# A change to a kernel

A Trainium2 kernel in Tile. Each change is traced through the code before it is run; then its result is given, and at the end why.

## The inputs

From the reference program:

~~~python
D_MODEL = 1024
BATCH = 1
SEQ = 1024
DEPTH = 2
GRID_W = 64
CTX_LEN = 256
N_ATT_HEADS = 4
ATT_HEAD_DIM = 64
ATT_V_DIM = 2 * ATT_HEAD_DIM
QK_WIDTH = N_ATT_HEADS * 2 * ATT_HEAD_DIM
ATT_WIDTH = N_ATT_HEADS * ATT_V_DIM
CONV_WIDTH = D_MODEL // 4
CONV_WIDTH_K = 3
FOURIER_WIDTH = D_MODEL // 4
FOURIER_GROUPS = 4
FOURIER_GROUP_DIM = FOURIER_WIDTH // FOURIER_GROUPS
MIX_WIDTH = ATT_WIDTH + CONV_WIDTH + FOURIER_WIDTH
IN_WIDTH = 2 * QK_WIDTH + ATT_WIDTH + 3 * CONV_WIDTH + FOURIER_WIDTH
SPLITS = (QK_WIDTH, 2 * QK_WIDTH, 2 * QK_WIDTH + ATT_WIDTH,
          2 * QK_WIDTH + ATT_WIDTH + CONV_WIDTH,
          2 * QK_WIDTH + ATT_WIDTH + 2 * CONV_WIDTH,
          2 * QK_WIDTH + ATT_WIDTH + 3 * CONV_WIDTH)
D_FF = 4 * D_MODEL
Q_BLOCK = 128
ROPE_BASE = 10000.0
LN_EPS = 1e-5
RMS_EPS = 1e-5
DEEPNORM_ALPHA = (2 * DEPTH) ** 0.25
DEEPNORM_BETA = (8 * DEPTH) ** -0.25
kernel_name = "hymba_diffattn_conv_fnet_deepnorm_trunk"
def setup_inputs(seed: int = 0) -> dict:
    key = jax.random.key(seed)
    ks = jax.random.split(key, 20)
    f32 = jnp.float32
    D = D_MODEL
    x = jax.random.normal(ks[0], (BATCH, SEQ, D), f32)
    c = jax.random.normal(ks[1], (BATCH, D), f32)
    ctx = jax.random.normal(ks[2], (BATCH, CTX_LEN, D), f32)
    c_ctx = jax.random.normal(ks[3], (D,), f32)
    w_mod = jax.random.normal(ks[4], (DEPTH, D, 6 * D), f32) * D ** -0.5
    b_mod = jax.random.normal(ks[5], (DEPTH, 6 * D), f32) * 0.02
    col_scale = jnp.ones((IN_WIDTH,), f32).at[2 * QK_WIDTH:2 * QK_WIDTH + ATT_WIDTH].set(DEEPNORM_BETA)
    w_in = jax.random.normal(ks[6], (DEPTH, D, IN_WIDTH), f32) * D ** -0.5 * col_scale
    diff_lambda = jax.random.normal(ks[7], (DEPTH, 4, ATT_HEAD_DIM), f32) * 0.1
    subln_w = 1.0 + 0.02 * jax.random.normal(ks[8], (DEPTH, ATT_V_DIM), f32)
    conv_w = jax.random.normal(ks[9], (DEPTH, CONV_WIDTH_K, CONV_WIDTH), f32) * CONV_WIDTH_K ** -0.5
    conv_b = jax.random.normal(ks[10], (DEPTH, CONV_WIDTH), f32) * 0.02
    w_out = jax.random.normal(ks[11], (DEPTH, MIX_WIDTH, D), f32) * MIX_WIDTH ** -0.5 * DEEPNORM_BETA
    ln1_g = 1.0 + 0.02 * jax.random.normal(ks[12], (DEPTH, D), f32)
    ln1_b = 0.02 * jax.random.normal(ks[13], (DEPTH, D), f32)
    w_up = jax.random.normal(ks[14], (DEPTH, D, D_FF), f32) * D ** -0.5 * DEEPNORM_BETA
    w_down = jax.random.normal(ks[15], (DEPTH, D_FF, D), f32) * D_FF ** -0.5 * DEEPNORM_BETA
    ln2_g = 1.0 + 0.02 * jax.random.normal(ks[16], (DEPTH, D), f32)
    ln2_b = 0.02 * jax.random.normal(ks[17], (DEPTH, D), f32)
    return {"x": x, "c": c, "ctx": ctx, "c_ctx": c_ctx, "w_mod": w_mod, "b_mod": b_mod,
            "w_in": w_in, "diff_lambda": diff_lambda, "subln_w": subln_w, "conv_w": conv_w,
            "conv_b": conv_b, "w_out": w_out, "ln1_g": ln1_g, "ln1_b": ln1_b, "w_up": w_up,
            "w_down": w_down, "ln2_g": ln2_g, "ln2_b": ln2_b}
def setup_inputs(seed=0):
    import zlib
    import numpy as np
    out = dict(_drawn_inputs(seed))
    spreads = {}
    factors = {'b_mod': 2.808, 'diff_lambda': 3.539, 'subln_w': 8.0, 'conv_b': 8.0}
    for name, (base, spread) in spreads.items():
        noise = np.random.default_rng([zlib.crc32(name.encode()), seed]).standard_normal(out[name].shape)
        drawn = base * np.exp(spread * noise) if base else spread * noise
        out[name] = __import__('jax').numpy.asarray(drawn.astype(out[name].dtype))
    for name, factor in factors.items():
        out[name] = (out[name] * factor).astype(out[name].dtype)
    return out
~~~

## The kernel

This version passes the check below. Parts that the changes do not touch are left out, as marked.

~~~python
import math
import numpy as np
import concourse.bacc as bacc
import concourse.bass as bass
import concourse.tile as tile
from concourse import mybir
from concourse.bass_utils import run_bass_kernel_spmd
F32 = mybir.dt.float32
F32R = mybir.dt.float32r
AF = mybir.ActivationFunctionType
ALU = mybir.AluOpType
AX = mybir.AxisListType
PSUM = bass.MemoryType.PSUM
DRAM = bass.MemoryType.DRAM
D = 1024
SEQ = 1024
CTX = 256
TOK = SEQ + CTX
DEPTH = 2
NH = 4
FF = 4096
KT = D // 128
NFF = FF // 128
ALPHA = (2 * DEPTH) ** 0.25
SCALE = 64 ** -0.5
LN_EPS = 1e-5
RMS_EPS = 1e-5
Q0, K0, U0, GB0, GC0, FB0 = 0, 4, 8, 10, 12, 14
REST = [(0, 2), (0, 3), (0, 4), (0, 5), (1, 0), (1, 1), (1, 2), (1, 3), (1, 4), (1, 5)]
NREST0 = 3
# ... lines 31 to 37 stand in the diff
PREK = 5
BGS = 3
FILL = 2
MANA = None
LAG = 3
HLOAD = (4, 1)
VLOAD = (2, 0)
SLICES = (3, 5, 8)
SQ = 'scalar'
def host_layout(a):
    a = {k: np.asarray(v) for k, v in a.items()}
# ... lines 49 to 102 left out
def chunks(n):
    out = []
    c = 0
    while c < n:
        out.append((c, min(512, n - c)))
        c += 512
    return out
class Prog:
    def __init__(self, nc, tc, a, out, pools):
        self.nc, self.tc, self.a, self.out = nc, tc, a, out
        self.cp, self.sp, self.pp, self.dp = pools
        self.n = 0
        self.wsrc, self.wrdy = [], []
        self.WQ = 2
# ... lines 117 to 122 stand in the diff
    def s5(self, dt=F32, shape=(128, 1280)):
        return self.sp.tile(list(shape), dt, tag="s5", bufs=self.N5, name=self.nm("a"))
    def s4(self, dt=F32, shape=(128, 1024)):
        return self.sp.tile(list(shape), dt, tag="s4", bufs=self.N4, name=self.nm("b"))
    def sm(self, shape, dt=F32, bufs=4, tag=None):
        tag = tag or "sm" + "x".join(map(str, shape))
        return self.cp.tile(list(shape), dt, tag=tag, bufs=bufs, name=self.nm("c"))
    def cst(self, shape, dt=F32):
        n = self.nm("k")
        return self.cp.tile(list(shape), dt, tag=n, bufs=1, name=n)
    def p3(self):
        t = self.pp.tile([128, 3, 512], F32, tag="p3", bufs=2, name=self.nm("p"))
        return t.rearrange("p a b -> p (a b)")
    def p1(self):
        return self.pp.tile([128, 512], F32, tag="p1", bufs=2, name=self.nm("q"))
    def dr(self, shape, dt=F32):
        n = self.nm("d")
        return self.dp.tile(list(shape), dt, tag=n, bufs=1, name=n)
    def load(self, dst, src):
        if dst.dtype == F32R:
            dst = dst.bitcast(F32)
        self.last_load = self.nc.sync.dma_start(dst, src).ins
    def store(self, dst, src):
        if src.dtype == F32R:
            src = src.bitcast(F32)
        self.sq.dma_start(dst, src)
    def lo(self, out, x, hi, eng=None):
        (eng or self.nc.vector).tensor_tensor(out, x, hi, op=ALU.subtract)
    def mm3(self, out, lh, ll, rh, rl, start, stop):
        mm = self.nc.tensor.matmul
        mm(out, lh, rh, start=start, stop=False)
        mm(out, lh, rl, start=False, stop=False)
        mm(out, ll, rh, start=False, stop=stop)
    def wq_push(self, src, shape, los=None):
        self.wsrc.append((src, shape, los))
    def wq_fill(self, depth):
        while self.wsrc and len(self.wrdy) < depth:
            src, shape, los = self.wsrc.pop(0)
            self.wrdy.append(self.wblock(src, shape, los=los))
    def wget(self):
        self.wq_fill(1)
        return self.wrdy.pop(0)
    def run_bg(self, n):
        while n > 0 and self.bg:
            try:
                n -= next(self.bg[0])
            except StopIteration:
                self.bg.pop(0)
    def flush_bg(self):
# ... lines 172 to 178 stand in the diff
        self.load(c, self.a["cT"])
        self.one = self.cst([128, 2])
        nc.vector.memset(self.one, 1.0)
        self.mhalf = self.cst([128, 10])
        nc.vector.memset(self.mhalf, -0.5)
        self.sT = self.cst([128, KT, 2])
        nc.scalar.activation(self.sT, c, AF.Exp, scale=-1.0)
        nc.vector.tensor_scalar(self.sT, self.sT, 1.0, None, op0=ALU.add)
        nc.vector.reciprocal(self.sT, self.sT)
        nc.vector.tensor_tensor(self.sT, self.sT, c, op=ALU.mult)
# ... lines 189 to 191 left out
        self.modc = self.cst([128, 2, 6, 2, KT])
        self.bmc = self.cst([128, 2, 6, KT])
        self.fold4 = self.cst([4, 2])
        self.grow = {}
# ... lines 196 to 202 left out
    def lam(self):
        nc = self.nc
        dl = self.s4(F32, [128, 2, 4, 64])
        self.load(dl.rearrange("p a b c -> p (a b c)"), self.a["dl"].to_broadcast([128, 512]))
        pr = self.s4(F32, [128, 2, 2, 64])
        dv = dl.rearrange("p a (b two) c -> p a b two c", two=2)
        nc.vector.tensor_tensor(pr, dv[:, :, :, 0], dv[:, :, :, 1], op=ALU.mult)
        sm = self.cst([128, 2, 2])
        nc.vector.reduce_sum(sm, pr, axis=AX.X)
        ex = self.cst([128, 2, 2])
        nc.scalar.activation(ex, sm, AF.Exp)
        self.nlam = self.cst([128, 2])
        nc.vector.tensor_tensor(self.nlam, ex[:, :, 1], ex[:, :, 0], op=ALU.subtract)
        for l in range(2):
# ... lines 217 to 267 stand in the diff
        B = self.cst([128, 2, KT])
        for v in vecs:
            nc.vector.tensor_tensor(A[:, v], self.lnc[:, lc, which], self.modc[:, l, ch + 1, v], op=ALU.mult)
            nc.vector.tensor_tensor(B[:, v], self.lnc[:, lc, which + 1], self.modc[:, l, ch + 1, v], op=ALU.mult)
            nc.vector.tensor_tensor(B[:, v], B[:, v], self.modc[:, l, ch, v], op=ALU.add)
        return A, B
    def first_xmod(self):
        nc = self.nc
        X, raw, wm, pm, rs = [], {}, {}, {}, {}
        def loads(k):
            if k < KT:
                raw[k] = [self.s4(F32, [128, 4, 256]) for _ in range(2)] + [self.s5()]
# ... lines 280 to 328 left out
        ps = [self.p3(), self.p3()]
        self.wq_push(self.a["wi"][0, FB0], [128, KT, 128])
        self.wq_push(self.a["wi"][0, FB0 + 1], [128, KT, 128])
        W = []
        for i in range(KT + 2):
# ... lines 334 to 336 left out
            if i == 1:
                W = [self.wget(), self.wget()]
# ... lines 339 to 346 left out
    def wblock(self, src, shape, eng=None, los=None):
        raw = self.s4(F32, shape)
        self.load(raw, src)
        hi = self.s4(F32R, shape)
        lo = (los or self.s4)(F32R, shape)
        self.nc.scalar.copy(hi, raw)
        self.lo(lo, raw, hi, eng)
        return hi, lo
    def proj(self, X, n, bg=0):
        wh, wl = self.wget()
        self.wq_fill(self.WQ)
        ps = self.p3()
        for c, w in chunks(n):
            if bg:
                self.run_bg(1)
            for kt in range(KT):
                xh, xl = X[kt]
# ... lines 364 to 371 stand in the diff
                yield True
                continue
            c, w = g
            for i in range(2):
                if ps[i] is None:
                    ps[i] = self.p3()
                for kt in range(KT):
                    xh, xl = X[kt]
                    self.mm3(ps[i][:, c:c + w], ws[i][0][:, kt], ws[i][1][:, kt], xh[:, c:c + w], xl[:, c:c + w],
                             kt == 0, kt == KT - 1)
                    if kt % per == per - 1:
                        yield False
        self.ready = ps
# ... lines 385 to 396 left out
        hi = self.s5(F32R)
        lo = self.s5(F32R)
# ... lines 399 to 405 left out
    def vproj(self, X, l, pair):
# ... lines 407 to 409 left out
        for t in range(TOK // 128):
            ps = self.p1()
            sl = slice(128 * t, 128 * t + 128)
# ... lines 413 to 429 left out
        hi = self.s5(F32R)
        lo = self.s5(F32R)
# ... lines 432 to 436 left out
        ps = self.proj(X, n)
# ... lines 438 to 441 left out
        ps = self.proj(X, n)
# ... lines 443 to 454 left out
        ps = self.proj(X, n)
# ... lines 456 to 500 left out
        raw = self.s4(F32, [128, 3, 256])
# ... lines 502 to 505 left out
        cs = []
# ... lines 507 to 546 left out
    def in_proj(self, X, l, PS=None):
# ... lines 548 to 567 left out
        self.WQ = WQ
# ... lines 569 to 572 left out
        self.bg = [self.mod_rest(i) for i in (range(NREST0) if l == 0 else ())]
# ... lines 574 to 578 left out
        st = {}
# ... lines 580 to 610 left out
    def head_load(self, h, l):
# ... lines 612 to 615 left out
        for p in range(2):
# ... lines 617 to 624 left out
            Q.append(q)
            K.append(k)
        return Q, K
    def att_S(self, h, qb, keys, p):
        nc = self.nc
        Q, K = self.heads[h]
        k0 = 128 * keys[0]
        nkey = 128 * len(keys)
        qs = slice(128 * qb, 128 * qb + 128)
        ps = self.p3()
        for c, w in chunks(nkey):
# ... lines 636 to 642 stand in the diff
        e = self.s5()
        self.nc.scalar.activation(e[:, :nkey], ps[:, :nkey], AF.Exp, bias=mx, accum_out=s)
# ... lines 645 to 651 stand in the diff
        nc.gpsimd.tensor_tensor(E[0][:, :nkey], E[1][:, :nkey], E[0][:, :nkey], op=ALU.add)
    def att_T(self, nk, E, aT, b, g):
        nc = self.nc
        w = min(4, nk - 4 * g)
        pt = self.p1().rearrange("p (a q) -> p a q", q=128)
        for i in range(w):
            c = 128 * (4 * g + i)
            nc.tensor.transpose(pt[:, i], E[0][:, c:c + 128], self.ident)
        yield
        bs = slice(128 * b, 128 * b + 128)
# ... lines 662 to 670 left out
        for i, kt in enumerate(keys):
# ... lines 672 to 676 left out
    def att_stat(self, n, oT, sums, m):
# ... lines 678 to 682 left out
        ps = self.p1()
# ... lines 684 to 686 left out
        pv = ps[:, 0:2 * nb].rearrange("p (t two) -> p t two", two=2)[:, :, 0]
# ... lines 688 to 710 left out
        hi = self.s5(F32R)
        lo = self.s5(F32R)
# ... lines 713 to 721 left out
        for _ in self.att_stat(n, oT, sums, m):
            pass
        hi, lo = self.last
# ... lines 725 to 739 left out
    def attention_steps(self, l):
        jobs = []
# ... lines 742 to 748 left out
        st = {}
        tails = []
# ... lines 751 to 769 left out
        for i in range(N + LAG + 1):
            T, L = [], []
            k = i - LAG
            if 0 <= k < N:
                kh, kqb, kkeys, kb, _, klast = jobs[k]
# ... lines 775 to 777 left out
                E = st[k][0]
                T = [self.att_T(nk, E, st["aT", kh, kqb], kb, g) for g in range((nk + 3) // 4)]
            def t(g):
                if g < len(T):
                    next(T[g])
            def c(g):
                if g < len(T):
                    next(T[g], None)
            if i < N:
                h, qb, keys, b, first, last = jobs[i]
                nkey = 128 * len(keys)
                if first:
# ... lines 790 to 796 stand in the diff
            if i == 1:
                v1(6)
                for kt in range(KT):
                    self.wq_push(self.a["wo"][l, kt], [128, D], self.s5)
                self.vh[0] = self.v_load(0)
            run_tails()
            t(0)
            av()
            c(0)
            if i < N:
                e0 = self.att_X(*a0, nkey, S[0])
# ... lines 808 to 827 left out
            if 0 <= k < N:
# ... lines 829 to 831 left out
                elif kh and kqb == 2:
                    tails.append(self.att_fin(l, kh - 1, *st["h", kh - 1]))
        while avq:
            av()
        self.wq_fill(8)
        self.tails = tails
        self.last = self.s5(F32R), self.s5(F32R)
        self.fin = self.att_last(l, *st["h", NH - 1])
    def stats(self, y):
        nc = self.nc
        st = self.sm([128, 2, 6], bufs=3)
        for i in range(2):
# ... lines 844 to 853 stand in the diff
        r, m, _ = self.stats(y)
        self.nc.scalar.activation(y, y, AF.Identity, bias=m, scale=r)
    def bcast(self, ap):
        t = self.s4()
        self.load(t, ap.to_broadcast([128, D]))
        return t
    def to_T(self, ys, A, B, v, X, t0):
        nc = self.nc
        w = 128 * len(ys)
        for kp in range(KT // 2):
            pt = self.p1()
# ... lines 865 to 870 left out
            for k in range(2):
                kt = 2 * kp + k
                hi, lo = X[kt]
                sl = slice(t0, t0 + w)
                pk = pt[:, w * k:w * k + w]
                tk = tmp[:, w * k:w * k + w]
                nc.scalar.activation(hi[:, sl], pk, AF.Identity, bias=B[:, v, kt:kt + 1],
                                     scale=A[:, v, kt:kt + 1])
# ... lines 879 to 881 left out
                else:
                    nc.scalar.activation(tk, pk, AF.Identity, bias=B[:, v, kt:kt + 1],
                                         scale=A[:, v, kt:kt + 1])
                self.lo(lo[:, sl], tk, hi[:, sl], nc.gpsimd)
            yield
    def out_proj(self, l):
        nc = self.nc
        n = TOK if l == 0 else SEQ
        T = n // 128
        W = [self.wget() for kt in range(KT)]
        A, B = self.fold(l, 0, l, 3, (0, 1) if l == 0 else (0,))
# ... lines 893 to 897 left out
        self.yn = {}
        gs = {}
        X2 = []
        ld = {}
# ... lines 902 to 910 left out
        def mload(t, parts=((0, 4, 8), (1, 0, 3))):
# ... lines 912 to 926 left out
        def post(t):
            ps = ld.pop(t)[2]
            v = int(t >= 8)
            if v not in gs:
                gs[v] = self.bcast(self.grow[(l, 2, v)])
            xr = self.s4()
            self.load(xr, self.xres[t])
            y = self.s4()
            nc.vector.tensor_tensor(y, ps[:, :D], gs[v], op=ALU.mult)
            if l:
                nc.gpsimd.tensor_tensor(xr, xr, lg, op=ALU.mult)
                nc.gpsimd.tensor_tensor(xr, xr, lb, op=ALU.add)
                nc.vector.tensor_tensor(y, y, xr, op=ALU.add)
            else:
                nc.vector.scalar_tensor_tensor(y, xr, ALPHA, y, op0=ALU.mult, op1=ALU.add)
            self.layernorm(y)
            self.yn[t] = self.dr([128, D])
            self.store(self.yn[t], y)
            return y
# ... lines 946 to 958 left out
        for _ in self.fin:
            pass
        mms(1, 512, 1)
        for t in range(T):
# ... lines 963 to 969 left out
            if t == T - 1:
                self.wq_fill(2)
            ys[t] = post(t)
            if t == 1:
                X2 += [(self.s5(F32R), self.s5(F32R)) for _ in range(KT)]
            if t % 2 == 0 and t >= 2:
                work.append(self.to_T([ys.pop(t - 2), ys.pop(t - 1)], A, B, int(t - 2 >= 8), X2, 128 * (t - 2)))
        last = self.to_T([ys.pop(T - 2), ys.pop(T - 1)], A, B, int(T - 2 >= 8), X2, 128 * (T - 2))
        while work:
            step()
        if l == 0:
            groups = [(0, 512), (512, 512), None, (1024, 256)]
# ... lines 982 to 988 stand in the diff
                    pass
# ... lines 990 to 1027 stand in the diff
        if W is None:
            W = {0: [self.wget() for i in range(2)]}
            W[1] = W[0]
        self.wq_fill(2)
        for t in range(n // 128):
            sl = slice(128 * t, 128 * t + 128)
            if j == 0:
                self.acc.append(self.s4())
            pair = [self.p1(), self.p1()]
            seq = [(c, range(m)) for c in (0, 512)]
            if m > 2 and t == 0:
                seq = [(0, range(m - 1)), (512, range(m - 1)), (0, range(m - 1, m)), (512, range(m - 1, m))]
            for c, r in seq:
                ps = pair[c // 512]
                for i in r:
                    hh, hl = H[i]
                    wh, wl = W[int(t >= 8)][i]
                    self.mm3(ps, hh[:, sl], hl[:, sl], wh[:, c:c + 512], wl[:, c:c + 512], i == 0, i == m - 1)
                if r[-1] < m - 1:
                    continue
                a = self.acc[t][:, c:c + 512]
                if j == 0:
                    nc.scalar.copy(a, ps)
                else:
                    nc.vector.tensor_tensor(a, ps, a, op=ALU.add)
                if step:
# ... lines 1054 to 1061 stand in the diff
        for j in range(J - 1 - l):
            seq.append(("d", j))
            seq += [("u", f) for f in (2 * j + 3, 2 * j + 4) if f < NFF]
        if l:
            seq.append(("u", NFF - 1))
        return seq
    def mlp_push(self, l):
        self.WQ = 2
        for k, i in self.mlp_seq(l):
            if k == "u":
                self.wq_push(self.a["wu"][l, i], [128, KT, 128])
            else:
# ... lines 1074 to 1161 stand in the diff
        ys = {}
        work = []
        def step(k=1):
            for _ in range(k):
                if work:
                    try:
                        next(work[0])
                    except StopIteration:
                        work.pop(0)
# ... lines 1171 to 1189 left out
        def post(t):
            y = self.acc[t]
            self.layernorm(y)
            ys[t] = y
            resid(t)
            self.cur = t + 1
            if t == 5:
                while work:
                    step()
                self.in_push(l + 1)
                fill.append(self.pre(X, [(0, 512), None, (512, 512), None], FILL))
            if t % 2:
                work.append(pair(t - 1))
        fill = []
        self.cur = 0
        self.down(l, NFF // 2 - 1, self.lastH, n, post=post, W=W, step=tick)
        while len(work) > 1:
            step()
        for f in fill:
            for g in f:
                if not g:
                    step()
        while work:
            step()
# ... lines 1214 to 1220 stand in the diff
             tc.tile_pool(name="dp", bufs=1, space=DRAM) as dp:
            P = Prog(nc, tc, a, out, (cp, sp, pp, dp))
            with tc.manual_schedule():
                P.setup()
                X, PS = P.first_xmod()
            P.anchor = P.last_load
            P.small_loads()
            P.lam()
            P.xres = {t: a["xn"][128 * t:128 * t + 128] for t in range(10)}
# ... lines 1230 to 1236 stand in the diff
                    if step % 5 == 2:
                        X2 = r
                    if step % 5 == 4:
                        X = r
                    step += 1
    return P
def kernel(**inputs):
    arr = host_layout(inputs)
    arr.update(const_arrays())
    nc = bacc.Bacc("TRN2", target_bir_lowering=False, num_devices=1, dynamic_dma_scratch_size=1024)
    a = {k: nc.dram_tensor(k, list(v.shape), F32, kind="ExternalInput").ap() for k, v in arr.items()}
# ... lines 1248 to 1251 left out
~~~

## The check

Each version is built for the chip and then run in the instruction-level simulator with its race detector on. The run must end, and the outputs must be finite and agree with the reference within bounds. A version can fail by a data race, a semaphore race, a deadlock, NaN or inf, wrong values, a read of memory that it has not written, or a refusal by the build. The simulator fills memory that was never written with NaN and refuses most reads of bytes that still belong to an earlier tile. Tile gives a tile its slot at its first write; tiles of one tag take their slots in the order in which the code first writes them, while other ready work may be reordered; a deadlock over slots is found when the kernel is built.

## Change 1, to the kernel above

~~~diff
--- before.py
+++ after.py
@@ -31,7 +31,7 @@
 ORDER = ["k0 u0 u1 F k2 q0 c0 g0 k1 v0 c1 q1 q2 g1 q3 k3 v1", "k0 q0 v0 F u0 c0 g0 k1 q1 u1 c1 g1 k2 q2 k3 q3 v1"]
 WQ = 2
 BG = 4
-BGM = 1
+BGU = (1, 1)
 RY = 1
 PRE = 4
 BGD = 1
@@ -117,6 +117,7 @@
         self.sq = getattr(nc, SQ)
         self.bg = []
         self.modtail = []
+        self.tailq = []
     def nm(self, s):
         self.n += 1
         return f"{s}_{self.n}"
@@ -172,7 +173,8 @@
         while self.bg:
             self.run_bg(1)
         while self.modtail:
-            self.modtail.pop(0)()
+            self.tailq.append(self.modtail.pop(0))
+        self.flush_tails()
     def setup(self):
         nc = self.nc
         c = self.s4(F32, [128, KT, 2])
@@ -217,51 +219,77 @@
             li = 0.8 - 0.6 * math.exp(-0.3 * l)
             nc.vector.tensor_scalar(self.nlam[:, l:l + 1], self.nlam[:, l:l + 1], -li, None, op0=ALU.add)
             nc.vector.tensor_scalar(self.sub[:, l:l + 1], self.sub[:, l:l + 1], 1.0 - li, None, op0=ALU.mult)
-    def mod_rest(self, idx):
+    def mod_jobs(self, idx):
         nc = self.nc
         l, ch = REST[idx]
         vecs = (0, 1) if (l == 0 or ch < 2) else (0,)
-        for q in range(4):
+        acc = {}
+        def job(q, kt):
             cs = slice(256 * q, 256 * q + 256)
-            acc = {v: self.sp.tile([128, 256], F32, tag="ma", bufs=4, name=self.nm("m")) for v in vecs}
-            for kt in range(0, KT, 2):
+            def load():
                 w = self.sp.tile([128, 2, 256], F32, tag="mw", bufs=2, name=self.nm("w"))
                 with self.tc.issue_after(self.anchor):
                     self.load(w, self.a["wmr"][idx, :, kt:kt + 2, cs])
+                return w
+            def run(w):
+                if kt == 0:
+                    acc[q] = {v: self.sp.tile([128, 256], F32, tag="ma", bufs=4, name=self.nm("m")) for v in vecs}
                 for v in vecs:
+                    a = acc[q][v]
                     for i in range(2):
                         s = self.sT[:, kt + i, v:v + 1]
                         if kt + i == 0:
-                            nc.vector.tensor_scalar(acc[v], w[:, i], s, None, op0=ALU.mult)
+                            nc.vector.tensor_scalar(a, w[:, i], s, None, op0=ALU.mult)
                         else:
-                            nc.vector.scalar_tensor_tensor(acc[v], w[:, i], s, acc[v], op0=ALU.mult, op1=ALU.add)
+                            nc.vector.scalar_tensor_tensor(a, w[:, i], s, a, op0=ALU.mult, op1=ALU.add)
                 if kt == 4 and self.modtail:
-                    self.modtail.pop(0)()
-                yield 1
-            self.modtail.append(self.mod_tail(l, ch, q, acc))
+                    self.tailq.append(self.modtail.pop(0))
+                if kt == KT - 2:
+                    self.modtail.append(self.mod_tail(l, ch, q, acc.pop(q)))
+            return load, run
+        return [job(q, kt) for q in range(4) for kt in range(0, KT, 2)]
+    def mod_rest(self, idx):
+        for load, run in self.mod_jobs(idx):
+            run(load())
+            self.flush_tails()
+            yield 1
+    def flush_tails(self):
+        while self.tailq:
+            for _ in self.tailq.pop(0):
+                pass
+    def stream(self, jobs):
+        w = jobs[0][0]()
+        for i, (_, run) in enumerate(jobs):
+            nx = jobs[i + 1][0]() if i + 1 < len(jobs) else None
+            run(w)
+            w = nx
+            yield 1
     def mod_tail(self, l, ch, q, acc):
         nc = self.nc
         cs = slice(256 * q, 256 * q + 256)
         ks = slice(2 * q, 2 * q + 2)
-        def run():
-            for v, a in acc.items():
-                ps = self.p1()
-                if ch in (2, 5):
-                    row = self.sm([1, 256], bufs=2, tag="row")
-                    self.load(row, self.a["bmr"][l, ch:ch + 1, cs])
-                    nc.tensor.matmul(ps[0:2, 0:256], self.one, a, start=True, stop=True)
-                    nc.vector.tensor_tensor(row, ps[0:1, 0:256], row, op=ALU.add)
-                    if (l, ch, v) not in self.grow:
-                        self.grow[(l, ch, v)] = self.dr([1, 1024])
-                    self.store(self.grow[(l, ch, v)][:, cs], row)
-                else:
-                    for i in range(2):
-                        nc.tensor.matmul(ps[:, 2 * i:2 * i + 2], a[:, 128 * i:128 * i + 128], self.one,
-                                         start=True, stop=True)
-                    pv = ps[:, 0:4].rearrange("p (k two) -> p k two", two=2)[:, :, 0]
-                    nc.vector.scalar_tensor_tensor(self.modc[:, l, ch, v, ks], pv, float(ch in (1, 4)),
-                                                   self.bmc[:, l, ch, ks], op0=ALU.add, op1=ALU.add)
-        return run
+        ps = {}
+        for v, a in acc.items():
+            ps[v] = self.p1()
+            if ch in (2, 5):
+                nc.tensor.matmul(ps[v][0:2, 0:256], self.one, a, start=True, stop=True)
+            else:
+                for i in range(2):
+                    nc.tensor.matmul(ps[v][:, 2 * i:2 * i + 2], a[:, 128 * i:128 * i + 128], self.one,
+                                     start=True, stop=True)
+        yield
+        for v in acc:
+            if ch in (2, 5):
+                row = self.sm([1, 256], bufs=2, tag="row")
+                self.load(row, self.a["bmr"][l, ch:ch + 1, cs])
+                nc.vector.tensor_tensor(row, ps[v][0:1, 0:256], row, op=ALU.add)
+                if (l, ch, v) not in self.grow:
+                    self.grow[(l, ch, v)] = self.dr([1, 1024])
+                self.store(self.grow[(l, ch, v)][:, cs], row)
+            else:
+                pv = ps[v][:, 0:4].rearrange("p (k two) -> p k two", two=2)[:, :, 0]
+                nc.vector.scalar_tensor_tensor(self.modc[:, l, ch, v, ks], pv, float(ch in (1, 4)),
+                                               self.bmc[:, l, ch, ks], op0=ALU.add, op1=ALU.add)
     def fold(self, l, which, lc, ch, vecs):
         nc = self.nc
         A = self.cst([128, 2, KT])
@@ -364,8 +392,9 @@
                 self.mm3(ps[:, c:c + w], wh[:, kt], wl[:, kt], xh[:, c:c + w], xl[:, c:c + w],
                          kt == 0, kt == KT - 1)
         return ps
-    def pre(self, X, groups, per):
+    def pre(self, X, groups, per, ahead=0):
         ws = [self.wget() for _ in range(2)]
+        self.wq_fill(ahead)
         ps = [None, None]
         for g in groups:
             if g is None:
@@ -636,7 +665,7 @@
             ks = slice(k0 + c, k0 + c + w)
             nc.tensor.matmul(ps[:, c:c + w], Q[p][:, qs], K[p][0][:, ks], start=True, stop=False)
             nc.tensor.matmul(ps[:, c:c + w], Q[p][:, qs], K[p][1][:, ks], start=False, stop=True)
-        mx = self.sm([128, 1], bufs=12)
+        mx = self.sm([128, 1], bufs=16)
         nc.vector.reduce_max(mx, ps[:, :nkey], axis=AX.X, negate=True)
         return ps, mx
     def att_X(self, ps, mx, nkey, s):
@@ -645,7 +674,7 @@
         return e
     def att_mix(self, l, nkey, E, S):
         nc = self.nc
-        cf = self.sm([128, 1], bufs=12)
+        cf = self.sm([128, 1], bufs=16)
         nc.vector.reciprocal(cf, S[1])
         nc.vector.scalar_tensor_tensor(cf, cf, self.nlam[:, l:l + 1], S[0], op0=ALU.mult, op1=ALU.mult)
         nc.gpsimd.tensor_scalar(E[1][:, :nkey], E[1][:, :nkey], cf, 0.0, op0=ALU.mult, op1=ALU.add)
@@ -790,7 +819,7 @@
                     st["h", h] = (self.s5(), self.sm([128, 10], bufs=3, tag="sums"),
                                   self.sm([128, 10], bufs=3, tag="mrow"))
                 sums = st["h", h][1]
-                S = [sums[:, qb + b:qb + b + 1], self.sm([128, 1], bufs=12)]
+                S = [sums[:, qb + b:qb + b + 1], self.sm([128, 1], bufs=16)]
                 a0 = self.att_S(h, qb + b, keys, 0)
             if i == 0:
                 v1(5)
@@ -844,10 +873,10 @@
             nc.vector.bn_stats(st[:, i], y[:, 512 * i:512 * i + 512])
         mv = self.sm([128, 2], bufs=4, tag="mv")
         nc.vector.bn_aggr(mv, st)
-        r = self.sm([128, 1], bufs=12)
+        r = self.sm([128, 1], bufs=16)
         nc.vector.tensor_scalar(r, mv[:, 1:2], LN_EPS, None, op0=ALU.add)
         nc.gpsimd.tensor_tensor(r, r, self.mhalf[:, 0:1], op=ALU.pow)
-        m = self.sm([128, 1], bufs=12)
+        m = self.sm([128, 1], bufs=16)
         nc.vector.scalar_tensor_tensor(m, mv[:, 0:1], -1.0, r, op0=ALU.mult, op1=ALU.mult)
         return r, m, mv[:, 0:1]
     def layernorm(self, y):
@@ -982,7 +1011,7 @@
         else:
             groups = [(0, 512), (512, 256), None, (768, 256)]
         k = 0
-        for f in self.pre(X2, groups, PRE):
+        for f in self.pre(X2, groups, PRE, 1):
             k += 1
             if f:
                 for _ in last:
@@ -990,38 +1019,30 @@
             elif k >= PREK:
                 next(last, None)
         return X2
-    def resid_rows(self, l, T):
+    def resid_jobs(self, l, T):
         nc = self.nc
         self.X2d = {t: self.dr([128, D]) for t in range(T)}
-        for q in range(2):
-            G = [[self.sp.tile([128, 256], F32, tag="ma", bufs=4, name=self.nm("m")) for _ in range(2)]
-                 for _ in range(2)]
-            for i in range(2):
-                cs = slice(512 * q + 256 * i, 512 * q + 256 * i + 256)
-                for j in range(2):
-                    self.load(G[j][i], self.a["lnr"][l, j:j + 1, cs].to_broadcast([128, 256]))
+        G = {}
+        def job(q, t):
             cs = slice(512 * q, 512 * q + 512)
-            for t in range(T):
+            def load():
+                if q not in G:
+                    G[q] = [[self.sp.tile([128, 256], F32, tag="ma", bufs=4, name=self.nm("m")) for _ in range(2)]
+                            for _ in range(2)]
+                    for i in range(2):
+                        c = slice(512 * q + 256 * i, 512 * q + 256 * i + 256)
+                        for j in range(2):
+                            self.load(G[q][j][i], self.a["lnr"][l, j:j + 1, c].to_broadcast([128, 256]))
                 w = self.sp.tile([128, 2, 256], F32, tag="mw", bufs=2, name=self.nm("w"))
-                with self.tc.issue_after(self.anchor):
-                    self.load(w.rearrange("p a b -> p (a b)"), self.yn[t][:, cs])
+                self.load(w.rearrange("p a b -> p (a b)"), self.yn[t][:, cs])
+                return w
+            def run(w):
                 for i in range(2):
-                    nc.vector.tensor_tensor(w[:, i], w[:, i], G[0][i], op=ALU.mult)
-                    nc.vector.tensor_tensor(w[:, i], w[:, i], G[1][i], op=ALU.add)
-                nc.gpsimd.dma_start(self.X2d[t][:, cs], w.rearrange("p a b -> p (a b)"))
-                yield RY
-    def up(self, X2, l, f, n, split=False):
-        nc = self.nc
-        ps = self.ready.pop(0) if f < 2 else self.proj(X2, n)
-        r = self.s5()
-        hi, lo = self.s5(F32R), self.s5(F32R)
-        for c, w in chunks(n) if split else [(0, n)]:
-            s = slice(c, c + w)
-            nc.scalar.activation(r[:, s], ps[:, s], AF.Relu)
-            nc.scalar.activation(hi[:, s], r[:, s], AF.Square)
-            nc.gpsimd.tensor_tensor(r[:, s], r[:, s], r[:, s], op=ALU.mult)
-            self.lo(lo[:, s], r[:, s], hi[:, s])
-        return hi, lo
+                    nc.vector.tensor_tensor(w[:, i], w[:, i], G[q][0][i], op=ALU.mult)
+                    nc.vector.tensor_tensor(w[:, i], w[:, i], G[q][1][i], op=ALU.add)
+                self.store(self.X2d[t][:, cs], w.rearrange("p a b -> p (a b)"))
+            return load, run
+        return [job(q, t) for q in range(2) for t in range(T)]
     def down(self, l, j, H, n, post=None, W=None, step=None):
         nc = self.nc
         m = len(H)
@@ -1054,8 +1075,6 @@
                     step()
             if post:
                 post(t)
-            elif l == 0 or t % 2:
-                self.run_bg(BGD)
     def mlp_seq(self, l):
         seq = [("u", 0), ("u", 1), ("u", 2)]
         J = NFF // 2
@@ -1074,88 +1093,262 @@
                 for e in range(2):
                     self.wq_push(self.a["wd"][l, 2 * i + e], [128, D])
     def mlp(self, X2, l):
+        with self.tc.manual_schedule():
+            self.mlp_steps(X2, l)
+    def wload(self):
+        if self.wsrc:
+            src, shape, _ = self.wsrc.pop(0)
+            raw = self.s4(F32, shape)
+            self.load(raw, src)
+            self.wraw.append(raw)
+    def wconv(self):
+        if self.wraw:
+            raw = self.wraw.pop(0)
+            hi, lo = self.s4(F32R, raw.shape), self.s4(F32R, raw.shape)
+            self.nc.scalar.copy(hi, raw)
+            self.lo(lo, raw, hi)
+            self.wrdy.append((hi, lo))
+    def mlp_steps(self, X2, l):
         nc = self.nc
         n = TOK if l == 0 else SEQ
+        T = n // 128
+        nd = NFF // 2 - 1 - l
         self.acc = []
-        self.WQ = 2
+        self.gs = {}
+        self.wraw = []
+        self.anchor = self.last_load
         H = {}
-        seq = self.mlp_seq(l)
-        nd = NFF // 2 - 1 - l
-        lastf = []
-        self.gs = {}
+        los = []
+        jobs = self.resid_jobs(l, T)
+        if l == 0:
+            for i in range(NREST0, len(REST)):
+                jobs += self.mod_jobs(i)
+        bg = self.stream(jobs)
+        tails = []
+        def lo():
+            if los:
+                los.pop(0)()
+        def evac(f, ps, split=False):
+            r, hi, lw = self.s5(), self.s5(F32R), self.s5(F32R)
+            H[f] = hi, lw
+            for c, w in chunks(n) if split else [(0, n)]:
+                s = slice(c, c + w)
+                nc.scalar.activation(r[:, s], ps[:, s], AF.Relu)
+                nc.scalar.activation(hi[:, s], r[:, s], AF.Square)
+                nc.gpsimd.tensor_tensor(r[:, s], r[:, s], r[:, s], op=ALU.mult)
+                los.append(lambda s=s: self.lo(lw[:, s], r[:, s], hi[:, s]))
+        def back(k=1):
+            for _ in range(k):
+                next(bg, None)
+        def tail():
+            while self.tailq:
+                tails.append(self.tailq.pop(0))
+            for f in list(tails):
+                if next(f, 0) == 0:
+                    tails.remove(f)
+        def u(f, tasks, split=False):
+            wh, wl = self.wrdy.pop(0)
+            ps = self.p3()
+            h = 0
+            for c, w in chunks(n):
+                for k0 in (0, 4):
+                    for kt in range(k0, k0 + 4):
+                        xh, xl = X2[kt]
+                        self.mm3(ps[:, c:c + w], wh[:, kt], wl[:, kt], xh[:, c:c + w], xl[:, c:c + w],
+                                 kt == 0, kt == KT - 1)
+                    for g in tasks.get(h, ()):
+                        g()
+                    h += 1
+                if split and c + w < n:
+                    evac_part(f, ps, c, w)
+            while tails:
+                tail()
+            if split:
+                evac_part(f, ps, c, w)
+            else:
+                evac(f, ps)
+        def evac_part(f, ps, c, w):
+            if f not in H:
+                H[f] = self.s5(F32R), self.s5(F32R), self.s5()
+            hi, lw, r = H[f]
+            s = slice(c, c + w)
+            nc.scalar.activation(r[:, s], ps[:, s], AF.Relu)
+            nc.scalar.activation(hi[:, s], r[:, s], AF.Square)
+            nc.gpsimd.tensor_tensor(r[:, s], r[:, s], r[:, s], op=ALU.mult)
+            los.append(lambda: self.lo(lw[:, s], r[:, s], hi[:, s]))
+        def d(j, tasks, post=None):
+            W = [self.wrdy.pop(0) for _ in range(2)]
+            Hj = [H.pop(2 * j), H.pop(2 * j + 1)]
+            for t in range(T):
+                sl = slice(128 * t, 128 * t + 128)
+                if j == 0:
+                    self.acc.append(self.s4())
+                for c in (0, 512):
+                    ps = self.p1()
+                    for i in range(2):
+                        self.mm3(ps, Hj[i][0][:, sl], Hj[i][1][:, sl], W[i][0][:, c:c + 512], W[i][1][:, c:c + 512],
+                                 i == 0, i == 1)
+                    a = self.acc[t][:, c:c + 512]
+                    if j == 0:
+                        nc.scalar.copy(a, ps)
+                    else:
+                        nc.vector.tensor_tensor(a, ps, a, op=ALU.add)
+                if post:
+                    post(t)
+                for g in tasks.get(t, ()):
+                    g()
+        xr = {}
+        def rload(t):
+            if t < T:
+                xr[t] = self.s4()
+                self.load(xr[t], self.X2d[t])
         def fold_res(t):
-            v = int(t >= 8)
-            if v not in self.gs:
-                self.gs[v] = self.bcast(self.grow[(l, 5, v)])
-            xr = self.s4()
-            self.load(xr, self.X2d[t])
-            y = self.acc[t]
-            nc.gpsimd.tensor_tensor(y, y, self.gs[v], op=ALU.mult)
-            nc.vector.scalar_tensor_tensor(y, xr, ALPHA, y, op0=ALU.mult, op1=ALU.add)
-        for k, i in seq:
-            if k == "u":
-                if l and i == NFF - 2:
-                    W = self.parts(R)
-                    R = self.scaled(l, (NFF - 2, NFF - 1), eng=nc.vector)
-                H[i] = self.up(X2, l, i, n, l and i == NFF - 1)
-                if i == BGS:
-                    self.anchor = self.last_load
-                    self.bg = [self.resid_rows(l, n // 128)]
-                    if l == 0:
-                        self.bg += [self.mod_rest(i) for i in range(NREST0, len(REST))]
-                if i >= BGS:
-                    self.run_bg(BGM)
-                if i == NFF - 3:
-                    self.flush_bg()
-            else:
-                if l and i == nd - 1:
-                    self.gs[0] = self.bcast(self.grow[(l, 5, 0)])
-                    R = self.scaled(l, (NFF - 4, NFF - 3))
-                self.down(l, i, (H.pop(2 * i), H.pop(2 * i + 1)), n, post=fold_res if i == nd - 1 else None)
-        self.lastH = [H.pop(i) for i in range(2 * nd, NFF)]
-        if l:
-            self.lastW = W + self.parts(R, self.s5)
-    def scaled(self, l, fs, v=0, eng=None):
-        raws = []
-        for f in fs:
+            if t < T:
+                y = self.acc[t]
+                nc.gpsimd.tensor_tensor(y, y, self.gs[int(t >= 8)], op=ALU.mult)
+            if t:
+                y = self.acc[t - 1]
+                nc.vector.scalar_tensor_tensor(y, xr.pop(t - 1), ALPHA, y, op0=ALU.mult, op1=ALU.add)
+            rload(t + 2)
+        R, S = [], []
+        def rawload(f):
             raw = self.s4()
             self.load(raw, self.a["wd"][l, f])
-            (eng or self.nc.gpsimd).tensor_tensor(raw, raw, self.gs[v], op=ALU.mult)
-            raws.append(raw)
-        return raws
-    def parts(self, raws, al=None):
-        W = []
-        for raw in raws:
-            hi, lo = [(al or self.s4)(F32R, [128, D]) for _ in range(2)]
-            self.nc.scalar.copy(hi, raw)
-            self.lo(lo, raw, hi)
-            W.append((hi, lo))
-        return W
-    def finish_last(self, l):
+            R.append(raw)
+        def rawmul(eng):
+            raw = R.pop(0)
+            eng.tensor_tensor(raw, raw, self.gs[0], op=ALU.mult)
+            S.append(raw)
+        self.lastW = []
+        def rawconv():
+            raw = S.pop(0)
+            hi, lw = self.s4(F32R, [128, D]), self.s4(F32R, [128, D])
+            nc.scalar.copy(hi, raw)
+            self.lo(lw, raw, hi)
+            self.lastW.append((hi, lw))
+        ld, cv = self.wload, self.wconv
+        v, p = nc.vector, nc.gpsimd
+        ready = self.ready
+        while len(self.wrdy) < 1:
+            ld()
+            cv()
+        evac(0, ready[0])
+        evac(1, ready[1])
+        ld()
+        ld()
+        nh = 6 if l == 0 else 4
+        if l == 0:
+            u(2, {0: [cv, lo], 1: [cv, lo, ld], 3: [cv], 4: [ld]})
+        else:
+            u(2, {0: [cv, lo], 1: [cv, lo, ld], 2: [cv], 3: [ld]})
+        NB = BGU[l]
+        for j in range(nd):
+            last = j == nd - 1
+            if last:
+                self.gs[0] = self.bcast(self.grow[(l, 5, 0)])
+                if l == 0:
+                    self.gs[1] = self.bcast(self.grow[(l, 5, 1)])
+                rload(0)
+                rload(1)
+                tk = {2: [cv], 3: [lo]}
+                if l:
+                    tk[T - 2] = [lambda: rawload(NFF - 4)]
+                    tk[T - 1] = [lambda: fold_res(T), lambda: rawload(NFF - 3)]
+                else:
+                    tk[T - 1] = [lambda: fold_res(T)]
+                d(j, tk, fold_res)
+                break
+            d(j, {2: [cv], 3: [lo], T - 3: [ld], T - 2: [ld]})
+            b = lambda: back(NB)
+            if l == 0:
+                u(2 * j + 3, {0: [cv], 1: [b, tail], 2: [cv, lo, tail], 3: [ld, b, tail], 4: [b, tail], 5: [tail]})
+                u(2 * j + 4, {0: [b, lo, tail], 1: [cv, tail], 2: [b, tail], 3: [ld, b, tail], 4: [b, tail], 5: [tail]})
+            else:
+                u(2 * j + 3, {0: [cv], 1: [b], 2: [cv, lo, ld], 3: [b]})
+                u(2 * j + 4, {0: [b, lo], 1: [cv], 2: [ld, b], 3: []})
+        if l == 0:
+            for _ in bg:
+                pass
+            self.flush_bg()
+            u(NFF - 1, {0: [lo, lambda: rawload(NFF - 2), lambda: rawload(NFF - 1)], 1: [lambda: rawmul(p)],
+                        2: [lambda: rawmul(p)], 3: [rawconv], 4: [rawconv, lo], 5: [lo]}, True)
+            while los:
+                lo()
+            self.lastH = [H.pop(NFF - 2), H.pop(NFF - 1)[:2]]
+            return
+        u(NFF - 3, {0: [ld, lo, lambda: rawmul(v)], 1: [lambda: rawmul(v), rawconv], 2: [rawconv], 3: [cv]})
+        u(NFF - 2, {0: [lo, lambda: rawload(NFF - 2)], 1: [lambda: rawload(NFF - 1)], 2: [lambda: rawmul(v)],
+                    3: [lambda: rawmul(v)]})
+        u(NFF - 1, {0: [lo, rawconv], 1: [rawconv], 3: [lo]}, True)
+        self.finish_last(l, [H[f][:2] for f in range(NFF - 4, NFF)], lo)
+    def finish_last(self, l, H, lo):
         nc = self.nc
         T = SEQ // 128
         lg = self.bcast(self.a["lnr"][l, 2:3])
         lb = self.bcast(self.a["lnr"][l, 3:4])
-        def post(t):
+        W = self.lastW
+        P = {}
+        halves = (slice(0, 512), slice(512, 1024))
+        def mm(t, c, r):
+            sl = slice(128 * t, 128 * t + 128)
+            if (t, c) not in P:
+                P[t, c] = self.p1()
+            for i in r:
+                self.mm3(P[t, c], H[i][0][:, sl], H[i][1][:, sl], W[i][0][:, c:c + 512], W[i][1][:, c:c + 512],
+                         i == 0, i == 3)
+        def fin1(t):
+            r, mv = st.pop(t)
+            m = self.sm([128, 1], bufs=16)
             y = self.acc[t]
-            r, m, mu = self.stats(y)
-            o = self.s4()
-            if t < T - 1:
-                nc.scalar.activation(y, y, AF.Identity, bias=m, scale=r)
-                nc.gpsimd.tensor_tensor(o, y, lg, op=ALU.mult)
-                nc.vector.tensor_tensor(o, o, lb, op=ALU.add)
-                self.store(self.out[128 * t:128 * t + 128], o)
-                return
-            for c in (slice(0, 512), slice(512, 1024)):
-                nc.vector.scalar_tensor_tensor(y[:, c], y[:, c], mu, lg[:, c], op0=ALU.subtract, op1=ALU.mult)
-            for c in (slice(0, 512), slice(512, 1024)):
-                nc.vector.scalar_tensor_tensor(o[:, c], y[:, c], r, lb[:, c], op0=ALU.mult, op1=ALU.add)
-                self.store(self.out[128 * t:128 * t + 128, c], o[:, c])
-        self.down(l, NFF // 2 - 1, self.lastH, SEQ, post=post, W=[self.lastW])
+            nc.vector.scalar_tensor_tensor(m, mv[:, 0:1], -1.0, r, op0=ALU.mult, op1=ALU.mult)
+            nc.scalar.activation(y, y, AF.Identity, bias=m, scale=r)
+            o[t] = self.s4()
+            nc.gpsimd.tensor_tensor(o[t], y, lg, op=ALU.mult)
+        def fin2(t):
+            nc.vector.tensor_tensor(o[t], o[t], lb, op=ALU.add)
+            self.store(self.out[128 * t:128 * t + 128], o.pop(t))
+        st, o = {}, {}
+        for t in range(T):
+            y = self.acc[t]
+            s6 = self.sm([128, 2, 6], bufs=3)
+            if t == 0:
+                mm(0, 0, range(3))
+                mm(0, 512, range(3))
+                lo()
+            for k, c in enumerate((0, 512)):
+                mm(t, c, range(3, 4) if t == 0 else range(4))
+                nc.vector.tensor_tensor(y[:, c:c + 512], P.pop((t, c)), y[:, c:c + 512], op=ALU.add)
+                nc.vector.bn_stats(s6[:, k], y[:, c:c + 512])
+                if k == 0 and t:
+                    fin1(t - 1)
+                if k == 0 and t > 1:
+                    fin2(t - 2)
+            if t == T - 1:
+                fin2(t - 1)
+            mv = self.sm([128, 2], bufs=4, tag="mv")
+            nc.vector.bn_aggr(mv, s6)
+            r = self.sm([128, 1], bufs=16)
+            nc.vector.tensor_scalar(r, mv[:, 1:2], LN_EPS, None, op0=ALU.add)
+            nc.gpsimd.tensor_tensor(r, r, self.mhalf[:, 0:1], op=ALU.pow)
+            st[t] = r, mv
+        x = self.s4()
+        for c in halves:
+            nc.vector.scalar_tensor_tensor(y[:, c], y[:, c], mv[:, 0:1], lg[:, c], op0=ALU.subtract, op1=ALU.mult)
+        for c in halves:
+            nc.vector.scalar_tensor_tensor(x[:, c], y[:, c], r, lb[:, c], op0=ALU.mult, op1=ALU.add)
+            self.store(self.out[128 * t:128 * t + 128, c], x[:, c])
     def finish(self, l):
         nc = self.nc
         n = TOK
-        W = {v: self.parts(self.scaled(l, (NFF - 2, NFF - 1), v), self.s5 if v else self.s4) for v in range(2)}
+        W = {0: self.lastW, 1: []}
+        for f in (NFF - 2, NFF - 1):
+            raw = self.s4()
+            self.load(raw, self.a["wd"][l, f])
+            nc.gpsimd.tensor_tensor(raw, raw, self.gs[1], op=ALU.mult)
+            hi, lo = self.s5(F32R, [128, D]), self.s5(F32R, [128, D])
+            nc.scalar.copy(hi, raw)
+            self.lo(lo, raw, hi)
+            W[1].append((hi, lo))
         X = []
         A, B = self.fold(l + 1, 2, l, 0, (0, 1))
         xres = {}
@@ -1214,7 +1407,7 @@
         self.xres = xres
         return X
 def build(nc, a, out, upto=99):
-    Prog.N5, Prog.N4 = 25, 21
+    Prog.N5, Prog.N4 = 25, 20
     with tile.TileContext(nc, schedule_with_timeline_sim=True) as tc:
         with tc.tile_pool(name="cp", bufs=1) as cp, tc.tile_pool(name="sp", bufs=1) as sp, \
              tc.tile_pool(name="pp", bufs=1, space=PSUM) as pp, \
@@ -1230,7 +1423,7 @@
             step = 0
             for l in range(DEPTH):
                 for f in (lambda: P.in_proj(X, l, PS if l == 0 else None), lambda: P.attention(l), lambda: P.out_proj(l),
-                          lambda: P.mlp(X2, l), lambda: P.finish_last(l) if l else P.finish(l)):
+                          lambda: P.mlp(X2, l), lambda: None if l else P.finish(l)):
                     if step >= upto:
                         return P
                     r = f()
~~~

### Trace

1. Hunks in order.
 - Constants: `BGM` goes, `BGU = (1, 1)` arrives.
 - `self.tailq`; `flush_bg` moves `modtail` into `tailq`, then calls `flush_tails`.
 - `mod_rest` becomes `mod_jobs` (load/run pairs; tags "ma" bufs 4, "mw" bufs 2), `stream`, and a generator `mod_tail` (tag p1, bufs 2).
 - `pre` gains `ahead`; `out_proj` passes 1.
 - `sm([128,1])` goes from 12 to 16 bufs.
 - `resid_rows` becomes `resid_jobs`, stores moved to `self.store`.
 - `up` goes; `down` loses its `run_bg`.
 - `mlp` becomes `mlp_steps` under `manual_schedule`; `finish_last` is rewritten; `finish` takes `self.lastW`.
 - `N4` goes from 21 to 20; the build list drops the `finish_last` call.

2. Weight queue. The printed `mlp_seq` gives u0 u1 u2 d0 u3 u4 d1 and so on. `pre` takes u0 and u1, and `wq_fill(1)` leaves u2 in `wrdy`. Two `ld()` put wd0 and wd1 in `wraw`. In `u(2)`: cv wd0, cv wd1, ld wu3, cv wu3, ld wu4. `d(0)` pops wd0 and wd1, converts wu4 at t=2, loads wd2 and wd3. `u(3)` pops wu3, converts wd2 and wd3, loads wu5. `u(4)` pops wu4, converts wu5, loads wu6. A middle trip repeats this shape. At l=0, j=13, `u(29)` loads wu31, `u(30)` converts it, and its own `ld` finds `wsrc` empty. Each pop receives its own block.

3. Low parts. Does `d` read an unwritten `lw`? `evac(0)` and `evac(1)` queue two; `u(2)` pops both. `evac(2)` is popped at t=3 of `d(0)`, which reads only H0 and H1. `evac(3)` is popped in `u(4)` at h=0, before `d(1)`. That closes for the loop. In l=0 `u(31)` ends with `while los: lo()`.

4. Slots of s5 (25): X2 takes 16. With H(2j), H(2j+1), H(2j+2) at two each and one `r`, the sum is 23. At l=1, H28 to H31 plus an `r` give 16+8+1 = 25. It fits.

5. Slots of s4 (20), l=0, steady `d`: acc 10, W 4, wu(2j+3) 2, wu(2j+4) 2, two raws: 20. It fits. Last `d(14)`: acc 10, W 4, wu31 2, gs 2, xr0 and xr1: 20. `fold_res(0)` then runs `rload(2)`, a 21st tile; xr0 is freed only by the `scalar_tensor_tensor` of `fold_res(1)`. If only the SP queue waits, DVE can still reach that instruction, so this alone is not certain.

6. Same at l=1, `d(13)`, t=2: acc 8, W 4, wu29 2, raw wu30 1, gs 1, xr2 to xr4 3: 19. `cv` adds `hi` (20) and `lo` (21). `lo` is first written by DVE, while the `scalar_tensor_tensor` that frees xr2 comes later on DVE, in `fold_res(3)`. The raw is freed only by that same `lo` write. In written order the wait has no exit. This is a second slot shortage, met later than the place below.

7. Background jobs, l=0. `resid_jobs` gives 2*10 = 20. `mod_jobs` runs for idx 3..9: 7*16 = 112. Total 132. Each j from 0 to 13 calls `b` three times in `u(2j+3)` (h=1,3,4) and four times in `u(2j+4)` (h=0,2,3,4): 7*14 = 98. So 34 jobs remain at `for _ in bg: pass`, starting at mod job 78, which is block 19, kt=4 (four jobs to a block).

8. Who runs tails inside that loop? `run` at kt=4 does only `self.tailq.append(self.modtail.pop(0))`. `stream` does not call `flush_tails`, and the loop body is `pass`. The tails therefore are all emitted afterwards, by `self.flush_bg()`. Inside the `u` calls `tail` follows each `b`, so tails there advance one at a time.

9. Tag "ma", 4 slots. Blocks 18 to 27 belong to REST[7] = (1,3), REST[8] = (1,4) and REST[9] = (1,5). `vecs` is `(0,)` there, so each block takes one tile. At the drain, block 18 sits in `modtail` with its tile unread and block 19 is under way. Blocks 18, 19, 20, 21 fill the four slots. Block 22's first write, a DVE `tensor_scalar`, needs the matmul of tail 18. Block 23 needs tail 19, block 24 needs tail 20. Blocks up to 27 are all written before any of those tails in code.

10. Can separate engine queues rescue it? PE could issue tail 18 and tail 19 into the two p1 slots, since they need only finished accumulators. Tail 20 needs a third p1 tile. That slot is freed by the DVE read of `ps[v]` in tail 18 (`scalar_tensor_tensor` into `modc`). That read comes after block 27 on DVE. The Trainium skill's TensorE page calls DVE strict FIFO. So DVE at block 24 waits for PE's tail 20, PE waits for a p1 slot, and the slot waits for a DVE instruction behind block 24. The cycle closes. A builder that places instructions strictly in code order stops sooner, at block 22.

11. Could the scheduler move the tails forward? The whole is inside `with self.tc.manual_schedule()` in `mlp`, written to hold the order. The old `mod_rest` ran the tail of the block before inline at kt=4, so at most two blocks held "ma" at once. The internals of `manual_schedule` are not printed, yet step 10 needs only order per engine.

12. Remaining places. Two tails at once in `u`: one tail is queued per four `b` calls and is finished by the next `tail`, so p1 holds at most two tiles. `evac_part` stores a triple; `[:2]` trims it in both uses. `finish_last`: acc 8, W 8, lg, lb, two `o`: 20. GpSimd operands (`mhalf`, `gs`, `raw`, `r`) are all SBUF. `self.gs[1]` is loaded before `finish` reads it. Space: s4 loses 4096 bytes per partition while `sm` grows by four small tiles, so it shrinks.

13. Weighing. The drain at the end of `mlp` for l=0 is a circular wait over "ma" and p1, certain with written order per engine. Step 5 comes earlier but is only possible; step 6 comes later and is of the same kind. All three point to a slot wait without end, to be found at build. No value or race fault was found ahead of them. The forecast is deadlock.

Verdict before the run: it deadlocks (chance of passing: 7 in 100).

### Result

The version deadlocked.

~~~text
DeadlockException: Deadlock detected!
Tile q_2063_12578 (needed by I-12579, InstMatmult from kernel.py::278) is waiting for a slot of tag 'p1' of pool 'pp' (bufs=2); all of that tag's slots are held by q_2061_12570, q_2062_12574.
Tile w_2044_12509 (needed by I-12510, InstDMACopy from kernel.py::145) is waiting for a slot of tag 'mw' of pool 'sp' (bufs=2); all of that tag's slots are held by w_2041_12500, w_2042_12504.
Tile m_2043_12506 (needed by I-12507, InstTensorScalarPtr from kernel.py::242) is waiting for a slot of tag 'ma' of pool 'sp' (bufs=4); all of that tag's slots are held by m_2023_12438, m_2028_12455, m_2033_12472, m_2038_12489.
If the tiles on a line above must be live at the same time, raise bufs= for their tag or give some of them another tag.
  line 1442, in kernel: build(nc, a, out)
  line 1411, in build: with tile.TileContext(nc, schedule_with_timeline_sim=True) as tc:
~~~

## Trying a fix

Steps 8 to 10 found it: `m_2043` is block 24, `m_2023` to `m_2038` blocks 20 to 23, `q_2063` tail 20 behind `q_2061` and `q_2062`; `w_2044` only follows. Tails must run inside the drain. Step 6's shortage needs its conversion before the residual loads.

~~~diff
--- before.py
+++ after.py
@@ -1249,7 +1249,8 @@
                 if l == 0:
                     self.gs[1] = self.bcast(self.grow[(l, 5, 1)])
+                cv()
                 rload(0)
                 rload(1)
-                tk = {2: [cv], 3: [lo]}
+                tk = {3: [lo]}
                 if l:
                     tk[T - 2] = [lambda: rawload(NFF - 4)]
@@ -1269,5 +1270,5 @@
         if l == 0:
             for _ in bg:
-                pass
+                self.flush_tails()
             self.flush_bg()
             u(NFF - 1, {0: [lo, lambda: rawload(NFF - 2), lambda: rawload(NFF - 1)], 1: [lambda: rawmul(p)],
~~~

In the drain each tail now frees its "ma" tile and its p1 tile before the block after next starts, so at most two accumulators stay live. At l=1 the early `cv()` leaves 17 s4 tiles, and three residual rows make 20; at l=0 it finds `wraw` empty. No pool grows. The main risk is the left-out code of `out_proj` and `finish`, which has 20 s4 slots where it had 21; a pass is still likelier than not. Chance of passing: 70 in 100.

The patched version passed the check.

The run confirms the drain repair: the build ends and the check passes, though the patched version was not run on a chip. The patch cures the deadlock. It runs each tail that is in `tailq` whole inside the drain, with no job between its matmuls and its Vector read, and moves the conversion of wu30 ahead of the residual loads and of `d`. That second hunk was not tested alone, so step 6's shortage remains a count. No other printed drain of `bg` lacks a flush.

## Why change 1 failed

The rule is in the message: a tile gets no slot while all of its tag's slots are held. Under `manual_schedule`, as the result bears out, the drain's later blocks stay ahead of the reads in the tails on VectorE, whose queue the Trainium skill calls strict FIFO. Before the change, `mod_rest` at kt=4 called the queued tail's matmuls and Vector reads at once, within the producer, so whoever drove the generator emitted them too.

On a chip. The build stops while the instructions are being ordered, so no program exists and nothing reaches a chip.

The trace in hindsight. Steps 7 to 10 decided it and hold: 98 of 132 jobs done, 34 left, and the cycle closing at block 24 and tail 20. Block 22, step 9's first waiter, got its slot because the matmuls of tail 18 could run first, and block 23 got its slot after those of tail 19, as step 10 allowed. Step 13 goes too far in one clause: it counts step 5 among three slot waits without end, where step 5 itself called its wait only possible.

Step 5's doubt is settled: no s4 wait is reported although the drain comes after `d(14)`. Step 6 recounts to 19 tiles plus `hi` and `lo`, 21 against 20; the failing run stopped before l=1, so no run showed it. Step 11 left the inside of `manual_schedule` open, and the result bears out order per engine.

To carry over. When consumers of pooled tiles are turned into deferred generators, check every loop that drives the producer, the final drain included, for a call that emits those consumers before the tag's slots run out.
